# A change to a kernel

A Trainium2 kernel in raw Bass. Each change is traced through the code before it is run; then its result is given, and at the end why.

## The inputs

From the reference program:

~~~python
D_MODEL = 1024
BATCH = 1
SEQ = 256
DEPTH = 2
GRID_W = 64
HEAD_DIM = 64
NORM_EPS = 1e-6
RW_HEADS = 8
RW_DIM = RW_HEADS * HEAD_DIM
DECAY_RANK = 64
ICLR_RANK = 64
GATE_RANK = 128
RWKV_GN_EPS = 64e-5
RW_IN = 3 * RW_DIM + DECAY_RANK + ICLR_RANK + GATE_RANK
ATT_HEADS = 8
ATT_KV_HEADS = 2
ATT_DIM = ATT_HEADS * HEAD_DIM
ATT_KV_DIM = ATT_KV_HEADS * HEAD_DIM
ATT_IN = ATT_DIM + 2 * ATT_KV_DIM
Q_BLOCK = 128
ROPE_THETA = 10000.0
E_IN = RW_IN + ATT_IN
GLA_HEADS = 4
GLA_DK = D_MODEL // 2
GLA_DV = D_MODEL
GLA_DKH = GLA_DK // GLA_HEADS
GLA_DVH = GLA_DV // GLA_HEADS
GLA_GATE_RANK = 16
GLA_GATE_NORM = 16.0
GLA_CHUNK = 64
O_IN = 2 * GLA_DK + GLA_DV + GLA_GATE_RANK + GLA_DV
D_FF = 2816
N_EXPERTS = 8
TOP_K = 2
D_FF_EXPERT = 3584
MOE_BLOCK = 128
N_EVEN = (DEPTH + 1) // 2
N_ODD = DEPTH // 2
kernel_name = 'hybrid_rwkv7_gqa_gla_moe_encoder'
~~~

The reference program's inputs, by name, type and shape:

~~~text
x: float32 [1, 256, 1024]
e_norm1: float32 [1, 1024]
e_w_in: float32 [1, 1024, 2560]
e_shift_mu: float32 [1, 1792]
e_w0_f: float32 [1, 512]
e_w_up_f: float32 [1, 64, 512]
e_w0_b: float32 [1, 512]
e_w_up_b: float32 [1, 64, 512]
e_a0_f: float32 [1, 512]
e_a_up_f: float32 [1, 64, 512]
e_a0_b: float32 [1, 512]
e_a_up_b: float32 [1, 64, 512]
e_g_up: float32 [1, 128, 512]
e_k_k: float32 [1, 512]
e_k_a: float32 [1, 512]
e_r_k: float32 [1, 512]
e_gn_w: float32 [1, 512]
e_gn_b: float32 [1, 512]
e_q_norm: float32 [1, 64]
e_k_norm: float32 [1, 64]
e_w_out: float32 [1, 1024, 1024]
e_norm2: float32 [1, 1024]
e_ffn_gate: float32 [1, 1024, 2816]
e_ffn_up: float32 [1, 1024, 2816]
e_ffn_down: float32 [1, 2816, 1024]
o_norm1: float32 [1, 1024]
o_w_in: float32 [1, 1024, 3088]
o_gate_up_f: float32 [1, 16, 512]
o_gate_bias_f: float32 [1, 512]
o_gate_up_b: float32 [1, 16, 512]
o_gate_bias_b: float32 [1, 512]
o_out_norm: float32 [1, 256]
o_w_out: float32 [1, 1024, 1024]
o_norm2: float32 [1, 1024]
o_router: float32 [1, 1024, 8]
o_exp_gate: float32 [1, 8, 1024, 3584]
o_exp_up: float32 [1, 8, 1024, 3584]
o_exp_down: float32 [1, 8, 3584, 1024]
~~~

## The kernel

This version passes the check below. Parts that the changes do not touch are left out, as marked.

~~~python
import concourse.bass as bass
from concourse import mybir
from contextlib import ExitStack
import numpy as np
D, S = 1024, 256
P = 128
KT = D // P
TT = S // P
HD = 64
RW = 512
RT = RW // P
C = 64
# ... lines 13 to 17 left out
E = 8
FE = 3584
FET = FE // P
CAP = 96
# ... lines 22 to 25 left out
GROUP = 3
# ... lines 27 to 64 left out
W_LO = W_HI + 2 * GROUP * D
N_SCRATCH = W_LO + 2 * GROUP * D
TOP = 229344
# ... lines 68 to 71 left out
def program(nc, io):
# ... lines 73 to 76 left out
    mul, add, sub = ALU.mult, ALU.add, ALU.subtract
# ... lines 78 to 80 left out
    def sem(name):
        return ctx.enter_context(nc.semaphore(name))
    with ctx:
        ring = sb("ring", [P, RING, GROUP * D])
        xT = sb("xT", [P, KT, S])
# ... lines 86 to 91 left out
        ps = [ctx.enter_context(nc.psum_tensor(f"bank{i}", [P, 512], f32)) for i in range(8)]
# ... lines 93 to 101 left out
        def area(at, *shape):
            n = int(np.prod(shape))
            v = scratch[:, at:at + n]
            if len(shape) == 1:
                return v
            names = "abcde"[:len(shape)]
            return v.rearrange(f"p ({' '.join(names)}) -> p {' '.join(names)}", **dict(zip(names, shape)))
        def two(b, n=2):
            return ps[b][:, :].rearrange("p (a b) -> p a b", a=n)
        def parts(name, at, shape):
            return tuple(nc.alloc_sbuf_tensor_at(f"{name}_{part}", [P] + shape, f32r, offset=TOP - 4 * (N_SCRATCH - a))
                         for part, a in zip(("high", "low"), at))
        x_split = parts("x", (X_HI, X_LO), [KT, S])
        w_split = parts("w", (W_HI, W_LO), [2, GROUP * D])
        def high_part(dst, src):
            return nc.scalar.activation(dst, src, ACT.Copy)
        def low_part(dst, src, high):
            return nc.vector.tensor_tensor(dst, src, high.bitcast(f32), sub)
# ... lines 120 to 123 left out
        ident = cst("ident")
        consts_loaded, rest_loaded, x_loaded = sem("consts_loaded"), sem("rest_loaded"), sem("x_loaded")
        slot_loaded = [sem(f"slot_loaded{i}") for i in range(RING)]
        back_loaded = [sem(f"back_loaded{i}") for i in range(RING)]
        front_high, back_high, front_split, back_split = (sem(n) for n in ("front_high", "back_high", "front_split", "back_split"))
        tile_done = sem("tile_done")
        x_high_ready, x_split_ready = sem("x_high_ready"), sem("x_split_ready")
        dve_order, act_order = sem("dve_order"), sem("act_order")
        squares_ready, sum_ready, rstd_ready, xn_ready = (sem(n) for n in ("squares_ready", "sum_ready", "rstd_ready", "xn_ready"))
# ... lines 133 to 141 left out
        def load_group(sp, g, src):
# ... lines 143 to 146 left out
            else:
                sp.dma_start(ring[:, g % RING, 0:2 * D], src[:, 0:2 * D]).then_inc(slot_loaded[g % RING], 16)
                sp.dma_start(ring[:, g % RING, 2 * D:], src[:, 2 * D:]).then_inc(back_loaded[g % RING], 16)
# ... lines 150 to 161 left out
        def split_high(act, g, free=None):
# ... lines 163 to 165 left out
            for n in range(GROUP):
                high_part(piece(w_split[0], g % 2, n), piece(ring, g % RING, n)).then_inc(back_high if n == 2 else front_high, 1)
# ... lines 168 to 178 left out
        def x_high(act, src, pairs=range(4), ready=None):
            for j in pairs:
                if ready:
                    ready(j)
                high_part(x_split[0][:, 2 * j:2 * j + 2], src[:, 2 * j:2 * j + 2]).then_inc(x_high_ready, 1)
        def x_low(dve, m, src, pairs=range(4), before=0):
            for i, j in enumerate(pairs):
                dve.wait_ge(x_high_ready, 4 * m + before + i + 1)
                two_tiles = slice(2 * j, 2 * j + 2)
                low_part(x_split[1][:, two_tiles], src[:, two_tiles], x_split[0][:, two_tiles]).then_inc(x_split_ready, 1)
# ... lines 189 to 204 left out
        def norm_scale(dve, n, gain):
            dve.wait_ge(rstd_ready, n + 1)
            for k in range(KT):
                nc.vector.scalar_tensor_tensor(xn[:, k], xT[:, k], par(gain, k), rstd[:, :], mul, mul).then_inc(xn_ready, 1)
        def norm_scale_split(dve, n, gain, m):
            dve.wait_ge(rstd_ready, n + 1)
            for j in range(4):
                for k in (2 * j, 2 * j + 1):
                    nc.vector.scalar_tensor_tensor(xn[:, k], xT[:, k], par(gain, k), rstd[:, :], mul, mul).then_inc(xn_ready, 1)
# ... lines 214 to 228 left out
        x_transposed, xT_ready, proj_copied = (sem(n) for n in ("x_transposed", "xT_ready", "proj_copied"))
        with nc.Block(no_gpsimd_drain=True) as block:
            @block.sync
            def _(sp):
                for t in range(TT):
                    sp.dma_start(x_tok[:, t], io["x"][t * P:(t + 1) * P, :]).then_inc(x_loaded, 16)
                first = CONST["cos"][0]
                sp.dma_start(const[:, 0:first], io["const"][:, 0:first]).then_inc(consts_loaded, 16)
                sp.dma_start(param[:, :], io["param"]).then_inc(consts_loaded, 16)
                for g in range(RING):
                    load_group(sp, g, stream[g])
                    if g == 1:
                        sp.dma_start(const[:, first:], io["const"][:, first:]).then_inc(rest_loaded, 16)
                        sp.dma_start(small[:, :], io["small"]).then_inc(rest_loaded, 16)
                load_ahead(sp, G_IN0, G_IN0 + N_IN0 - 1)
            @block.tensor
            def _(pe):
# ... lines 246 to 275 left out
            def _(act):
                act.wait_ge(consts_loaded, 32)
                split_high(act, 0)
                norm_rstd(act, 0)
                x_high(act, xn, ready=xn_pair(act, 0))
                split_high(act, 1)
                for j in range(10):
                    g = (2 * j + 1) // GROUP + 2
                    if g < N_IN0 and g > (2 * j - 1) // GROUP + 2:
                        split_high(act, g, GROUP * (g - 1))
                    act.wait_ge(tile_done, 2 * j + 2)
                    if j < 7:
                        dst = proj[:, 2 * j:2 * j + 2, 1:S + 1]
                    elif j < 9:
                        dst = qk[:, 2 * (j - 7):2 * (j - 7) + 2]
                    else:
                        nc.scalar.activation(qk[:, 4], ps[j % 4][:, 0:S], ACT.Copy)
                        nc.scalar.activation(v_tok.rearrange("p t n -> p (t n)"), ps[j % 4][:, S:2 * S], ACT.Copy)
                        break
                    nc.scalar.activation(dst, two(j % 4), ACT.Copy).then_inc(proj_copied, 1)
            @block.vector
            def _(dve):
                dve.wait_ge(consts_loaded, 32)
                for j in range(4):
                    dve.wait_ge(x_transposed, j + 1)
                    nc.vector.tensor_copy(xT[:, 2 * j:2 * j + 2], two(j)).then_inc(xT_ready, 1)
                dve.wait_ge(xT_ready, 4)
                norm_squares(dve, 0, squares0)
                split_low(dve, 0)
                norm_scale_split(dve, 0, "e_norm1", 0)
                split_low(dve, 1)
                dve_then(dve, nc.vector.memset(proj[:, :, 0:1], 0.0))
                dve_then(dve, nc.vector.memset(proj[:, :, S + 1:S + 2], 0.0))
                for j in range(7):
                    g = (2 * j + 1) // GROUP + 2
                    if g < N_IN0 and g > (2 * j - 1) // GROUP + 2:
                        split_low(dve, g)
                    dve.wait_ge(proj_copied, j + 1)
                    pair = proj[:, 2 * j:2 * j + 2]
                    dve_then(dve, nc.vector.tensor_tensor(shift_sum, pair[:, :, 0:S], pair[:, :, 2:S + 2], add))
                    dve_then(dve, nc.vector.scalar_tensor_tensor(shift_sum, shift_sum, 0.5, pair[:, :, 1:S + 1], mul, sub))
                    for i in range(2):
                        dve_then(dve, nc.vector.scalar_tensor_tensor(shifted[2 * j + i], shift_sum[:, i], par("mu", 2 * j + i),
                                                                     pair[:, i, 1:S + 1], mul, add))
# ... lines 320 to 323 left out
        (qk_sq_ready, qk_sum_ready, qk_rstd_ready, qk_normed, rotated, rope_ready, scores_ready, max_ready, exp_ready,
         probs_ready, probs_turned, turned_copied, heads_ready, heads_copied) = (
            sem(n) for n in ("qk_sq_ready", "qk_sum_ready", "qk_rstd_ready", "qk_normed", "rotated", "rope_ready", "scores_ready",
# ... lines 327 to 330 left out
        A, R, B, K = (area(at, 2, RT, S) for at in (A_, R_, B_, K_))
# ... lines 332 to 347 left out
        (low_ready, ranks_ready, sig_ready, kk_sq_ready, kk_sum_ready, kk_floor_ready, kk_scale_ready, gate_done, gate_copied,
         run_ready, scales_ready, bonus_in, bonus_sum) = (
            sem(n) for n in ("low_ready", "ranks_ready", "sig_ready", "kk_sq_ready", "kk_sum_ready", "kk_floor_ready",
                             "kk_scale_ready", "gate_done", "gate_copied", "run_ready", "scales_ready", "bonus_in", "bonus_sum"))
        kk_sq, kk_scale = run[:, 0], run[:, 1]
        with nc.Block(no_gpsimd_drain=True) as block:
            @block.vector
            def _(dve):
# ... lines 356 to 372 left out
                nc.vector.tensor_tensor(rope_flat, rope_flat, sq_qk, add).then_inc(rope_ready, 1)
# ... lines 374 to 443 left out
            def _(act):
# ... lines 445 to 462 left out
                for n in range(2):
                    nc.scalar.activation(halves(gate, n), two(6 + n), ACT.Copy).then_inc(gate_copied, 1)
# ... lines 465 to 472 left out
                def copy_turned(u):
# ... lines 474 to 476 left out
                    nc.scalar.activation(probs_t[:, u % 2], two(4 + u % 2), ACT.Copy).then_inc(turned_copied, 1)
                def copy_heads(i):
                    act.wait_ge(heads_ready, 2 * i + 2)
                    nc.scalar.activation(yT[:, 4 + i], ps[6 + i % 2][:, 0:S], ACT.Copy).then_inc(heads_copied, 1)
# ... lines 481 to 501 left out
            def _(pe):
# ... lines 503 to 584 left out
        (grams_ready, grams_taken_dve, grams_taken_act, w_ready, w_copied, u_ready, u_copied, y_ready, y_taken, s_ready,
         state_ready) = (sem(n) for n in names)
        inverse_ready = [sem(f"inverse_ready{q}") for q in range(2)]
        product_ready = [sem(f"product_ready{q}") for q in range(2)]
        product_masked = [sem(f"product_masked{q}") for q in range(2)]
        blocks_ready = [sem(f"blocks_ready{q}") for q in range(2)]
# ... lines 591 to 607 left out
        with nc.Block(no_gpsimd_drain=True) as block:
            @block.tensor
            def _(pe):
# ... lines 611 to 709 left out
            def _(act):
                for s in range(0, NCH, 2):
                    for q in range(2):
                        o = slots[q]
                        for n, (name, bank) in enumerate((("MT", 1), ("Bt", 5), ("Kt", 6), ("Vt", 7))):
                            if name == "Vt" and s + q >= 2:
                                continue
                            act.wait_ge(grams_ready, gram_groups(s + q) + bank + 1)
                            if name == "MT":
                                act.wait_ge(grams_ready, gram_groups(s + q) + 3)
                                for d in range(2):
                                    last = nc.scalar.activation(o[name][:, RT * d:RT * (d + 1)], side_by_side(1 + d)[:, :, 0], ACT.Copy)
                            else:
                                last = nc.scalar.activation(o[name], bank8(bank), ACT.Copy)
                            last.then_inc(grams_taken_act, 1)
                    for r in (s, s + 1):
                        act.wait_ge(w_ready, r + 1)
                        nc.scalar.activation(W, bank8(4), ACT.Copy).then_inc(w_copied, 1)
                        act.wait_ge(u_ready, r + 1)
                        nc.scalar.activation(U, bank8(5), ACT.Copy).then_inc(u_copied, 1)
            @block.vector
            def _(dve):
# ... lines 732 to 742 left out
                for s in range(0, NCH, 2):
                    for q in range(2):
# ... lines 745 to 755 left out
                        nc.vector.tensor_tensor(o["XT"], o["XT"], eye, add).then_inc(inverse_ready[q], 1)
# ... lines 757 to 767 left out
                            nc.vector.tensor_tensor(dirs(slots[q]["P"]), dirs(bank8(4 * q)), both(f"level{LEVELS[n]}"), mul)\
# ... lines 769 to 787 left out
        (mean_ready, centred, var_ready, y_rstd_ready, gated) = (
            sem(n) for n in ("mean_ready", "centred", "var_ready", "y_rstd_ready", "gated"))
        with nc.Block(no_gpsimd_drain=True) as block:
            @block.tensor
            def _(pe):
                for n in range(2):
                    nc.tensor.matmul(ps[n][:, :], cst("headsum"), halves(yA, n), start=True, stop=True).then_inc(mean_ready, 1)
                for n in range(2):
                    pe.wait_ge(centred, n + 1)
                    nc.tensor.matmul(ps[2 + n][:, :], cst("headsum"), halves(y_sq, n), start=True, stop=True).then_inc(var_ready, 1)
            @block.scalar
            def _(act):
                split_high(act, G_OUT0)
                x_high(act, yT, (2, 3))
                for n in range(2):
                    act.wait_ge(var_ready, n + 1)
                    act_then(act, nc.scalar.activation(halves(y_rstd, n), two(2 + n), ACT.Ln, scale=1.0 / HD, bias=par("gn_eps")))
                for n in range(2):
                    nc.scalar.activation(halves(y_rstd, n), halves(y_rstd, n), ACT.Exp, scale=-0.5).then_inc(y_rstd_ready, 1)
                x_high(act, yT, (0, 1), lambda j: act.wait_ge(gated, j + 1))
            @block.vector
            def _(dve):
                for n in range(2):
                    dve.wait_ge(mean_ready, n + 1)
                    dve_then(dve, nc.vector.scalar_tensor_tensor(halves(yA, n), two(n), -1.0 / HD, halves(yA, n), mul, add))
                    nc.vector.tensor_tensor(halves(y_sq, n), halves(yA, n), halves(yA, n), mul).then_inc(centred, 1)
                split_low(dve, G_OUT0)
                x_low(dve, 1, yT, (2, 3))
                for n in range(2):
                    dve.wait_ge(y_rstd_ready, n + 1)
                    y = halves(yA, n)
                    dve_then(dve, nc.vector.tensor_tensor(y, y, halves(y_rstd, n), mul))
                    for i in (2 * n, 2 * n + 1):
                        dve_then(dve, nc.vector.tensor_scalar(yA[:, i], yA[:, i], par("gn_w", i), par("gn_b", i), mul, add))
                    dve_then(dve, nc.vector.tensor_tensor(y, y, halves(bonus, n), add))
                    nc.vector.tensor_tensor(y, y, halves(gate, n), mul).then_inc(gated, 1)
                for n in range(2):
                    x_low(dve, 1, yT, (n,), 2 + n)
        out_added = sem("out_added")
# ... lines 827 to 837 left out
        def add_out(dve, use, first_tile, squares):
            for n in range(4):
                dve.wait_ge(tile_done, first_tile + 2 * n + 2)
                x = xT[:, 2 * n:2 * n + 2]
                nc.vector.tensor_tensor(x, x, two(n), add).then_inc(out_added, 1)
                dve.wait_ge(out_added, 8 * use + n + 1)
# ... lines 844 to 848 left out
        (acc_zero, pair_done, silu_ready, product_done, hidden_high, hidden_ready, down_done) = (
            sem(n) for n in ("acc_zero", "pair_done", "silu_ready", "product_done", "hidden_high", "hidden_ready", "down_done"))
        with nc.Block(no_gpsimd_drain=True) as block:
            @block.sync
            def _(sp):
                load_ahead(sp, G_IN0 + N_IN0 - 1, G_FFN + FT)
            @block.tensor
            def _(pe):
# ... lines 857 to 886 left out
            def _(act):
                split_high(act, G_OUT0 + 1)
                split_high(act, G_OUT0 + 2, T_OUT0 + 3)
                def pair_high(j, i=0):
                    g = G_FFN + j
                    act.wait_ge(slot_loaded[g % RING], i * 16 + 16 * (g // RING + 1))
                    for n in range(2):
                        high_part(piece(w_split[0], g % 2, n), piece(ring, g % RING, n)).then_inc(front_high, 1)
                def down_high(j):
                    g = G_FFN + j
                    high_part(piece(w_split[0], g % 2, 2), piece(ring, g % RING, 2)).then_inc(back_high, 1)
                def hidden(t, j):
# ... lines 899 to 901 left out
                    high_part(hidden_split[0][:, j % 2], hidden_f[:, j % 2]).then_inc(hidden_high, 1)
# ... lines 903 to 922 left out
            def _(dve):
# ... lines 924 to 932 left out
                def down_low(t, j):
                    g = G_FFN + j
                    dve.wait_ge(back_high, t + (G_FFN + 1))
                    low_part(piece(w_split[1], g % 2, 2), piece(ring, g % RING, 2), piece(w_split[0], g % 2, 2)).then_inc(back_split, 1)
                def hidden(t, j):
# ... lines 938 to 940 left out
                    low_part(hidden_split[1][:, j % 2], hidden_f[:, j % 2], hidden_split[0][:, j % 2]).then_inc(hidden_ready, 1)
# ... lines 942 to 945 left out
                dve.wait_ge(out_added, 4)
# ... lines 947 to 958 left out
                for n in range(4):
                    x = xT[:, 2 * n:2 * n + 2]
                    nc.vector.tensor_tensor(x, x, two(n), add).then_inc(out_added, 1)
# ... lines 962 to 969 left out
        (gates_loaded, low1_ready, proj1_copied, low1_copied, z_ready, z_copied) = (
            sem(n) for n in ("gates_loaded", "low1_ready", "proj1_copied", "low1_copied", "z_ready", "z_copied"))
# ... lines 972 to 974 left out
        abs_ready, log_ready, run1_ready, scales1_ready, qk1_ready = (
            sem(n) for n in ("abs_ready", "log_ready", "run1_ready", "scales1_ready", "qk1_ready"))
# ... lines 977 to 980 left out
        with nc.Block(no_gpsimd_drain=True) as block:
            @block.sync
            def _(sp):
                sp.dma_start(gate_up, io["gate_up"]).then_inc(gates_loaded, 16)
                load_ahead(sp, G_FFN + FT, G_OUT1)
            @block.tensor
            def _(pe):
# ... lines 988 to 1028 left out
            def _(act):
# ... lines 1030 to 1034 left out
                nc.scalar.activation(low1[0:GRANK, :], ps[4][0:GRANK, 0:S], ACT.Copy).then_inc(low1_copied, 1)
# ... lines 1036 to 1071 left out
            def _(dve):
                dve.wait_ge(out_added, 8)
# ... lines 1074 to 1114 left out
        (outputs_zero, k1_turned, k1_copied, att_ready, att_taken, att_masked, add1_ready, states_ready, o_ready, o_sq_ready, o_rstd_ready,
         o_scaled, o_turned, mixed1) = (
            sem(n) for n in ("outputs_zero", "k1_turned", "k1_copied", "att_ready", "att_taken", "att_masked", "add1_ready", "states_ready", "o_ready",
                             "o_sq_ready", "o_rstd_ready", "o_scaled", "o_turned", "mixed1"))
        with nc.Block(no_gpsimd_drain=True) as block:
            @block.vector
            def _(dve):
# ... lines 1122 to 1137 left out
                for s in range(3):
                    for n in range(4):
# ... lines 1140 to 1143 left out
                        if s == 0:
                            nc.vector.tensor_tensor(new, two(4 + n), scale, mul).then_inc(states_ready, 1)
# ... lines 1146 to 1164 left out
            def _(act):
                for n in range(4):
                    act.wait_ge(k1_turned, n + 1)
                    nc.scalar.activation(K_tok[:, n // 2, n % 2], ps[2 + n][:, :].rearrange("p (h n) -> p h n", h=GH), ACT.Copy)\
                        .then_inc(k1_copied, 1)
                for t in range(TT):
                    for h in range(GH):
                        act.wait_ge(o_ready, 2 * t + h // 2 + 1)
                        nc.scalar.activation(o_tok[:, t, h], ps[2 * t + h // 2][:, (h % 2) * S:(h % 2 + 1) * S], ACT.Square,
                                             accum_out=o_stats[:, 0, t, h:h + 1]).then_inc(o_sq_ready, 1)
                for t in range(TT):
                    act.wait_ge(o_sq_ready, GH * TT)
                    act_then(act, nc.scalar.activation(o_stats[:, 1, t], o_stats[:, 0, t], ACT.Ln, scale=1.0 / (2 * P), bias=par("eps")))
                for t in range(TT):
                    nc.scalar.activation(o_stats[:, 1, t], o_stats[:, 1, t], ACT.Exp, scale=-0.5).then_inc(o_rstd_ready, 1)
                split_high(act, G_OUT1)
                x_high(act, yT, ready=lambda j: act.wait_ge(mixed1, j + 1))
            @block.tensor
            def _(pe):
                pe.wait_ge(qk1_ready, 2)
                for t in range(TT):
                    for d in range(2):
                        for h in range(GH):
                            for b in range(2):
                                c = slice((2 * t + b) * C, (2 * t + b + 1) * C)
                                last = nc.tensor.matmul(bank8(t)[C * b:C * (b + 1), GH * d + h], K1[:, d, h, c], Q1[:, d, h, c], start=True, stop=True)
                    last.then_inc(att_ready, 1)
                for n in range(4):
                    for h in range(GH):
                        last = nc.tensor.transpose(ps[2 + n][:, h * P:(h + 1) * P], K1[:, n % 2, h, (n // 2) * P:(n // 2 + 1) * P], ident)
# ... lines 1195 to 1213 left out
                for s in range(3):
                    for n in range(4):
                        d = n // 2
                        c = s if d == 0 else NCH - 1 - s
                        rows = slice(C * (c % 2), C * (c % 2 + 1))
# ... lines 1219 to 1229 left out
                for t in range(TT):
                    for j in range(GH):
                        pe.wait_ge(o_scaled, GH * t + j + 1)
                        for v in range(2):
                            last = nc.tensor.transpose(ps[4 + j][:, v * S + t * P:v * S + (t + 1) * P], o_tok[:, t, j, v * P:(v + 1) * P], ident)
                        if t:
                            last.then_inc(o_turned, 1)
        w_moe = io["w_moe"].rearrange("e t p n -> (e t) p n")
        N_MOE = E * FET
        def load_front(sp, tile, g, split):
            sp.wait_ge(front_split, split)
            sp.dma_start(ring[:, g % RING, 0:2 * D], w_moe[bass.ds(tile, 1), :, 0:2 * D].rearrange("a p n -> (a p) n"))\
                .then_inc(slot_loaded[g % RING], 16)
        def load_back(sp, tile, g, split):
            sp.wait_ge(back_split, split)
            sp.dma_start(ring[:, g % RING, 2 * D:], w_moe[bass.ds(tile, 1), :, 2 * D:].rearrange("a p n -> (a p) n"))\
                .then_inc(back_loaded[g % RING], 16)
        def front_high_part(act, g, n, turns):
            if n == 0:
                act.wait_ge(slot_loaded[g % RING], (turns + (g // RING + 1)) * 16)
            high_part(piece(w_split[0], g % 2, n), piece(ring, g % RING, n)).then_inc(front_high, 1)
        def back_high_part(act, g, turns):
            act.wait_ge(back_loaded[g % RING], (turns + ((g - G_MOE) // RING + 1)) * 16)
            high_part(piece(w_split[0], g % 2, 2), piece(ring, g % RING, 2)).then_inc(back_high, 1)
        def front_low_part(dve, g, n, tiles):
            dve.wait_ge(front_high, tiles * 2 + (2 * g + n + 1))
            last = low_part(piece(w_split[1], g % 2, n), piece(ring, g % RING, n), piece(w_split[0], g % 2, n))
            if n:
                last.then_inc(front_split, 1)
        def back_low_part(dve, g, tiles):
            dve.wait_ge(back_high, tiles + (g + 1))
            low_part(piece(w_split[1], g % 2, 2), piece(ring, g % RING, 2), piece(w_split[0], g % 2, 2)).then_inc(back_split, 1)
        squares3 = area(0, KT, S)
        x_tok1 = area(0, TT, D)
        logits, top_idx_f = area(11264, TT, E), area(11280, TT, E)
        top = area(11296, TT, E)
        top_idx = sb("top_idx", [P, TT, E], u32)
        gap = area(11312, 4, TT)
        chosen, weight, hot = area(11328, TT, E), area(11344, TT, E), area(11360, 2, TT, E)
# ... lines 1269 to 1276 stand in the diff
                load_ahead(sp, G_OUT1, G_MOE)
                load_front(sp, RING, G_MOE + RING, G_MOE + 1)
                load_front(sp, RING + 1, G_MOE + RING + 1, G_MOE + 2)
                load_back(sp, RING, G_MOE + RING, G_MOE + 1)
            @block.tensor
# ... lines 1282 to 1287 stand in the diff
                        last = nc.tensor.matmul(ps[4][:, t * E:(t + 1) * E], xn[:, k, t * P:(t + 1) * P], sml("router")[:, k * E:(k + 1) * E],
# ... lines 1289 to 1294 stand in the diff
                pe.wait_ge(chosen_ready, 1)
                nc.tensor.matmul(ps[5][:, 0:E], cst("before"), chosen[:, 0], start=True, stop=True)
                nc.tensor.matmul(ps[5][:, E:2 * E], cst("ones"), chosen[:, 0], start=True, stop=False)
                nc.tensor.matmul(ps[5][:, E:2 * E], cst("before"), chosen[:, 1], start=False, stop=True)
                nc.tensor.matmul(ps[5][:, 2 * E:3 * E], cst("ones"), chosen[:, 0], start=True, stop=False)
                nc.tensor.matmul(ps[5][:, 2 * E:3 * E], cst("ones"), chosen[:, 1], start=False, stop=True).then_inc(ranks1_ready, 1)
            @block.scalar
            def _(act):
                split_high(act, G_OUT1 + 1)
                split_high(act, G_OUT1 + 2, T_OUT1 + 3)
                act.wait_ge(tile_done, T_OUT1 + 2 * GROUP)
                for n in range(2):
# ... lines 1307 to 1312 stand in the diff
                nc.scalar.activation(gap[:, 1], gap[:, 0], ACT.Exp).then_inc(gap_exp, 1)
                for n in range(4):
                    act.wait_ge(turned1, n + 1)
                    nc.scalar.activation(x_tok1[:, n // 2, (n % 2) * 512:(n % 2 + 1) * 512], ps[n][:, :], ACT.Copy).then_inc(tok1_copied, 1)
            @block.vector
            def _(dve):
# ... lines 1319 to 1327 left out
                dve.wait_ge(logits_ready, 1)
                dve_then(dve, nc.vector.tensor_copy(logits.rearrange("p t e -> p (t e)"), ps[4][:, 0:TT * E]))
# ... lines 1330 to 1333 left out
                nc.vector.tensor_tensor(gap[:, 0], top[:, :, 1], top[:, :, 0], sub).then_inc(gap_ready, 1)
# ... lines 1335 to 1337 left out
                nc.vector.tensor_tensor(chosen, hot[:, 0], hot[:, 1], add).then_inc(chosen_ready, 1)
                dve.wait_ge(gap_exp, 1)
                dve_then(dve, nc.vector.tensor_scalar(gap[:, 2], gap[:, 1], 1.0, None, add))
                dve_then(dve, nc.vector.reciprocal(gap[:, 2], gap[:, 2]))
                dve_then(dve, nc.vector.tensor_tensor(gap[:, 3], gap[:, 1], gap[:, 2], mul))
                for t in range(TT):
                    dve_then(dve, nc.vector.tensor_scalar(weight[:, t], hot[:, 0, t], gap[:, 2, t:t + 1], None, mul))
                    dve_then(dve, nc.vector.scalar_tensor_tensor(weight[:, t], hot[:, 1, t], gap[:, 3, t:t + 1], weight[:, t], mul, add))
                dve.wait_ge(ranks1_ready, 1)
                dve_then(dve, nc.vector.tensor_copy(rank.rearrange("p t e -> p (t e)"), ps[5][:, 0:2 * E]))
                dve_then(dve, nc.vector.tensor_copy(counts, ps[5][:, 2 * E:3 * E]))
                dve_then(dve, nc.vector.tensor_reduce(most, counts, AX, ALU.max))
                for p in range(PASSES):
# ... lines 1351 to 1369 stand in the diff
            def __init__(self, p):
                self.p, self.tiles0, self.e0 = p, N_MOE * p, E * p
                self.g0 = G_MOE + self.tiles0
        def all_passes(eng, body):
# ... lines 1374 to 1377 left out
        def moe_loads(sp, at):
# ... lines 1379 to 1387 left out
                for j in range(RING):
                    turn(i, j)
            for j in range(RING - 1):
                turn(N_MOE // RING - 1, j)
# ... lines 1392 to 1405 stand in the diff
                    for t in range(TT):
                        last = nc.tensor.matmul(ps[2 + n][:, (k % 4) * CAP:(k % 4 + 1) * CAP], x_tok1[:, t, k * P:(k + 1) * P],
                                                place_flat[:, bass.ds(e + t * E, 1)].rearrange("p a n -> p (a n)"),
                                                start=(t == 0), stop=(t == TT - 1))
                last.then_inc(gathered, 1)
            def pair_rows(t, rows):
                g = g0 + t
                w = tile_pair(g)
                for k in rows:
                    last = split_product(ps[4 + t % 2][0:CAP, 0:2 * P],  (slots_split[0][:, k], slots_split[1][:, k]),
# ... lines 1416 to 1418 left out
            def pair(e, at_tile, t, turned=True):
# ... lines 1420 to 1423 left out
                pair_rows(t, range(3, KT)).then_inc(pair_e_done, 1)
            def turn(e, at_tile, t):
                pe.wait_ge(hidden_e_ready, e * FET + at_tile + (tiles0 + t + 1))
                nc.tensor.transpose(ps[6 + t % 2][:, 0:CAP], hidden_e[0:CAP, t % 2], ident[0:CAP, 0:CAP]).then_inc(turned_e, 1)
            def down(e, at_tile, t, first=False):
                w = [piece(v, (g0 + t) % 2, 2) for v in w_split]
                pe.wait_ge(back_split, e * FET + at_tile + (g0 + t + 1))
                pe.wait_ge(turned_ready, e * FET + at_tile + (tiles0 + t + 1))
                for n in range(2):
                    last = split_product(ps[n][0:CAP, :], (turned_split[0][:, t % 2], turned_split[1][:, t % 2]),
                                   (w[0][:, n * 512:(n + 1) * 512], w[1][:, n * 512:(n + 1) * 512]), first, False, skip_group_check=True)
                last.then_inc(down_e_done, 1)
            def scatter(e, pieces):
# ... lines 1437 to 1445 stand in the diff
                    for t in range(1, RING + 1):
                        pair(e, i * RING, t + 1)
                        down(e, i * RING, t)
                for t in range(FET - RING + 1, FET - 1):
                    pair(e, 0, t + 1)
                    down(e, 0, t)
                if not last:
                    pe.wait_ge(back_copied, 4 * (p + 1))
                    gather(e + 1, 0)
                turn(e, 0, FET - 1)
                if not last:
                    gather(e + 1, 1)
                down(e, 0, FET - 1)
# ... lines 1459 to 1465 stand in the diff
                scatter(e, (2, 3))
                if not last:
                    down(e + 1, 0, 0, first=True)
            pe.wait_ge(placed, TT * (p + 1))
            if p:
                pe.wait_ge(x_added, 4 * e0)
            for n in range(2):
                gather(0, n)
# ... lines 1474 to 1483 stand in the diff
            expert(E - 1, True)
        def moe_activations(act, at):
            p, tiles0, e0, g0 = at.p, at.tiles0, at.e0, at.g0
            def gathered_high(e):
                for n in range(2):
                    act.wait_ge(gathered, e * 2 + (2 * e0 + n + 1))
                    high_part(slots_split[0][:, 4 * n:4 * n + 4], ps[2 + n][:, 0:4 * CAP].rearrange("p (a b) -> p a b", a=4))\
                        .then_inc(slots_high, 1)
            def step(e, i, t, front=True, back=True, gather=False):
                done = e * FET + i * RING + (tiles0 + t + 1)
                act.wait_ge(pair_e_done, done)
                nc.scalar.activation(silu_e[0:CAP, t % 2], ps[4 + t % 2][0:CAP, 0:P], ACT.Silu).then_inc(silu_e_ready, 1)
# ... lines 1496 to 1498 left out
                act.wait_ge(turned_e, done)
                high_part(turned_split[0][:, t % 2], ps[6 + t % 2][:, 0:CAP]).then_inc(turned_high, 1)
                if gather:
                    gathered_high(e + 1)
                if front:
                    front_high_part(act, g0 + t + 2, 1, turns)
                if back:
                    act.wait_ge(down_e_done, done)
                    back_high_part(act, g0 + t + 1, turns)
            def expert(e, last):
# ... lines 1509 to 1519 stand in the diff
                act.wait_ge(down_e_done, tiles0 + 1)
                for n in range(2):
                    front_high_part(act, g0, n, 0)
                back_high_part(act, g0, 0)
                for n in range(2):
                    front_high_part(act, g0 + 1, n, 0)
            def back_copy(n):
                act.wait_ge(back_turned, 4 * p + n + 1)
                nc.scalar.activation(back[0:CAP, 2 * n:2 * n + 2], ps[2 + n % 2][0:CAP, :].rearrange("p (a b) -> p a b", a=2), ACT.Copy)\
                    .then_inc(back_copied, 1)
# ... lines 1530 to 1535 left out
            with act.Fori(0, E - 1) as e:
                expert(e, False)
            expert(E - 1, True)
        def moe_elementwise(dve, at):
            p, tiles0, e0, g0 = at.p, at.tiles0, at.e0, at.g0
            dve_then(dve, nc.vector.tensor_scalar(rank_p, rank, float(CAP * p), None, sub))
            for t in range(TT):
                slots_b = cst("slots").unsqueeze(1).to_broadcast([P, E, CAP])
# ... lines 1544 to 1553 stand in the diff
                for n in range(2):
                    dve.wait_ge(slots_high, e * 2 + (2 * e0 + n + 1))
                    low_part(slots_split[1][:, 4 * n:4 * n + 4], ps[2 + n][:, 0:4 * CAP].rearrange("p (a b) -> p a b", a=4),
                             slots_split[0][:, 4 * n:4 * n + 4]).then_inc(slots_ready, 1)
# ... lines 1558 to 1565 stand in the diff
                nc.vector.tensor_tensor(hidden_e[0:CAP, t % 2], silu_e[0:CAP, t % 2], ps[4 + t % 2][0:CAP, P:2 * P], mul)\
                    .then_inc(hidden_e_ready, 1)
                if front:
                    front_low_part(dve, g0 + t + 2, 0, e * FET + at_tile)
                if added is not None:
                    add_scattered(added, (0, 1))
                dve.wait_ge(turned_high, count)
                low_part(turned_split[1][:, t % 2], ps[6 + t % 2][:, 0:CAP], turned_split[0][:, t % 2]).then_inc(turned_ready, 1)
# ... lines 1574 to 1579 left out
            def expert(e, last):
                with dve.Fori(0, TURNS) as i:
                    for t in range(1, RING + 1):
                        step(e, i * RING, t)
                for t in range(1, RING):
# ... lines 1585 to 1591 stand in the diff
                    step(e + 1, 0, 0, added=e)
                add_scattered(e, (2, 3))
            if p:
                for n in range(2):
                    front_low_part(dve, g0, n, 0)
# ... lines 1597 to 1601 left out
            with dve.Fori(0, E - 1) as e:
                expert(e, False)
            expert(E - 1, True)
        with nc.Block(no_gpsimd_drain=True) as block:
            @block.sync
            def _(sp):
                all_passes(sp, moe_loads)
            @block.tensor
            def _(pe):
                all_passes(pe, moe_products)
            @block.scalar
            def _(act):
                all_passes(act, moe_activations)
# ... lines 1615 to 1639 stand in the diff
    def put(name, v):
        a, b = CONST[name]
        out[:, a:b] = v
    p = np.arange(P)
    put("ident", np.eye(P))
# ... lines 1645 to 1669 left out
    put("slots", np.arange(CAP)[None])
    put("experts", np.arange(E)[None])
# ... lines 1672 to 1676 left out
def _groups(tiles):
# ... lines 1678 to 1680 left out
    return np.ascontiguousarray(out.reshape(n, GROUP, P, D).transpose(0, 2, 1, 3)).reshape(n, P, GROUP * D)
def _hidden_groups(gate, up, down):
    n = gate.shape[1] // P
    pairs = np.stack([_tiles(gate).reshape(n, P, KT, P), _tiles(up).reshape(n, P, KT, P)], 3)
    return np.concatenate([pairs.reshape(n, P, 2 * D), down.reshape(n, P, D)], 2)
def _arrays(i):
# ... lines 1687 to 1711 left out
    puts("router", i["o_router"][0].reshape(KT, P, E).transpose(1, 0, 2).reshape(P, KT * E))
# ... lines 1713 to 1715 left out
    q = w0[:, RW_IN:RW_IN + ATT].reshape(D, 2, 4, HD).transpose(0, 2, 1, 3).reshape(D, ATT)
# ... lines 1717 to 1729 left out
def kernel(**inputs):
# ... lines 1731 to 1734 left out
    io = {n: nc.dram_tensor(f"in_{n}", a.shape, mybir.dt.float32, kind="ExternalInput").ap() for n, a in arrays.items()}
    io["out"] = nc.dram_tensor("out_y", (S, D), mybir.dt.float32, kind="ExternalOutput").ap()
# ... lines 1737 to 1739 left out
~~~

## The check

Each version is built for the chip and then run in the instruction-level simulator with its race detector on. The run must end, and the outputs must be finite and agree with the reference within bounds. A version can fail by a data race, a semaphore race, a deadlock, NaN or inf, wrong values, a read of memory that it has not written, or a refusal by the build. The simulator fills memory that was never written with NaN and refuses most reads of bytes that still belong to an earlier tile.

## Change 1, to the kernel above

~~~diff
--- before.py
+++ after.py
@@ -1269,8 +1269,10 @@
         rank, counts = area(11392, TT, E), area(11408, E)
         most = area(11416, 1)
         more = sb("more", [P, PASSES], i32)
-        (logits_ready, turned1, tok1_copied, gap_ready, gap_exp, chosen_ready, ranks1_ready, routed) = (
-            sem(n) for n in ("logits_ready", "turned1", "tok1_copied", "gap_ready", "gap_exp", "chosen_ready", "ranks1_ready", "routed"))
+        x_res = area(13504, TT, D)
+        (logits_ready, turned1, tok1_copied, gap_ready, gap_exp, chosen_ready, ranks1_ready, routed, res_turned, res_copied) = (
+            sem(n) for n in ("logits_ready", "turned1", "tok1_copied", "gap_ready", "gap_exp", "chosen_ready", "ranks1_ready", "routed",
+                             "res_turned", "res_copied"))
         with nc.Block(no_gpsimd_drain=True) as block:
             @block.sync
             def _(sp):
@@ -1282,6 +1284,11 @@
             def _(pe):
                 project_out(pe, G_OUT1, T_OUT1, 4)
                 norm_sum(pe, 3, squares3)
+                for n in range(4):
+                    pe.wait_ge(out_added, 8 + 2 * (n // 2) + 2)
+                    for k in range(4 * (n // 2), 4 * (n // 2) + 4):
+                        last = nc.tensor.transpose(ps[n][:, (k % 4) * P:(k % 4 + 1) * P], xT[:, k, (n % 2) * P:(n % 2 + 1) * P], ident)
+                    last.then_inc(res_turned, 1)
                 for t in range(TT):
                     for k in range(KT):
                         pe.wait_ge(xn_ready, 3 * KT + k + 1)
@@ -1289,6 +1296,7 @@
                                                 start=(k == 0), stop=(k == KT - 1))
                 last.then_inc(logits_ready, 1)
                 for n in range(4):
+                    pe.wait_ge(res_copied, n + 1)
                     for k in range(4 * (n % 2), 4 * (n % 2) + 4):
                         last = nc.tensor.transpose(ps[n][:, (k % 4) * P:(k % 4 + 1) * P], xn[:, k, (n // 2) * P:(n // 2 + 1) * P], ident)
                     last.then_inc(turned1, 1)
@@ -1307,6 +1315,9 @@
                     front_high_part(act, G_MOE, n, 0)
                 back_high_part(act, G_MOE, 0)
                 norm_rstd(act, 3)
+                for n in range(4):
+                    act.wait_ge(res_turned, n + 1)
+                    nc.scalar.activation(x_res[:, n % 2, (n // 2) * 512:(n // 2 + 1) * 512], ps[n][:, :], ACT.Copy).then_inc(res_copied, 1)
                 for n in range(2):
                     front_high_part(act, G_MOE + 1, n, 0)
                 act.wait_ge(gap_ready, 1)
@@ -1351,19 +1362,19 @@
                     last = nc.vector.tensor_scalar(more[:, p:p + 1], most, float(CAP * p), None, ALU.is_gt)
                 last.then_inc(routed, 1)
         place = area(2048, TT, E, CAP)
-        placed_weight = area(3584, TT, E, CAP)
         back = area(5120, E, S)
+        back_now = nc.alloc_sbuf_tensor_at("back_now", [P, S], f32r, offset=TOP - 4 * (N_SCRATCH - 3584))
         silu_e, hidden_e = area(7168, 2, P), area(7168 + 2 * P, 2, P)
-        y_slot = area(7680, D)
+        y_split = parts("y", (11456, 11456 + D), [D])
         slots_split = parts("slots", (9216, 9216 + KT * CAP), [KT, CAP])
         turned_split = parts("turned", (9216 + 2 * KT * CAP, 9216 + (2 * KT + 2) * CAP), [2, CAP])
         place_flat, back_flat = area(2048, TT * E, CAP), area(5120, E * S)
-        rank_p = area(11424, TT, E)
-        (placed, weights_placed, back_turned, back_copied, gathered, slots_high, slots_ready, pair_e_done, silu_e_ready, hidden_e_ready, turned_e,
-         turned_high, turned_ready, down_e_done, y_copied, scattered, x_added) = (
-            sem(n) for n in ("placed", "weights_placed", "back_turned", "back_copied", "gathered", "slots_high", "slots_ready", "pair_e_done",
-                             "silu_e_ready", "hidden_e_ready", "turned_e", "turned_high", "turned_ready", "down_e_done", "y_copied",
-                             "scattered", "x_added"))
+        rank_p, weight_flat = area(11424, TT, E), area(11344, TT * E)
+        (placed, back_turned, back_copied, gathered, slots_high, slots_ready, pair_e_done, silu_e_ready, hidden_e_ready, turned_e,
+         turned_high, turned_ready, down_e_done, y_high, y_split_ready, scattered, x_added) = (
+            sem(n) for n in ("placed", "back_turned", "back_copied", "gathered", "slots_high", "slots_ready", "pair_e_done",
+                             "silu_e_ready", "hidden_e_ready", "turned_e", "turned_high", "turned_ready", "down_e_done", "y_high",
+                             "y_split_ready", "scattered", "x_added"))
         TURNS = FET // RING - 1
         SCATTER_BANK = [2, 3, 7, 2]
         class Pass:
@@ -1392,14 +1403,13 @@
             load_back(sp, N_MOE - 1, at.g0 + RING - 1, at.g0 + N_MOE - RING)
         def moe_products(pe, at):
             p, tiles0, e0, g0 = at.p, at.tiles0, at.e0, at.g0
-            def turn_weights(n):
-                pe.wait_ge(weights_placed, TT * (p + 1))
+            def turn_places(n):
                 if n >= 2:
                     pe.wait_ge(back_copied, 4 * p + n - 1)
                 for e in (2 * n, 2 * n + 1):
                     for t in range(TT):
                         last = nc.tensor.transpose(ps[2 + n % 2][0:CAP, (e % 2) * S + t * P:(e % 2) * S + (t + 1) * P],
-                                                   placed_weight[:, t, e], ident)
+                                                   place[:, t, e], ident)
                 last.then_inc(back_turned, 1)
             def gather(e, n):
                 for k in range(4 * n, 4 * n + 4):
@@ -1437,9 +1447,11 @@
                 for r in pieces:
                     if r == 3:
                         pe.wait_ge(x_added, e * 4 + (4 * e0 + 1))
-                    for k in (2 * r, 2 * r + 1):
-                        last = nc.tensor.matmul(ps[SCATTER_BANK[r]][:, (k % 2) * S:(k % 2 + 1) * S], y_slot[0:CAP, k * P:(k + 1) * P],
-                                                back_flat[0:CAP, bass.ds(e * S, S)], start=True, stop=True)
+                    half, t = r // 2, r % 2
+                    pe.wait_ge(y_split_ready, e * 2 + (2 * e0 + half + 1))
+                    for n in range(2):
+                        last = nc.tensor.matmul(ps[SCATTER_BANK[r]][:, :], back_now[0:CAP, t * P:(t + 1) * P],
+                                                y_split[n][0:CAP, half * 512:(half + 1) * 512], start=(n == 0), stop=(n == 1))
                     last.then_inc(scattered, 1)
             def expert(e, last):
                 with pe.Fori(0, TURNS) as i:
@@ -1459,7 +1471,6 @@
                 if not last:
                     pe.wait_ge(slots_ready, e * 2 + (2 * e0 + 4))
                     pair(e + 1, 0, 0, turned=False)
-                pe.wait_ge(y_copied, e * 2 + (2 * e0 + 2))
                 scatter(e, (0, 1))
                 if not last:
                     pair(e + 1, 0, 1)
@@ -1474,10 +1485,10 @@
             pe.wait_ge(slots_ready, 2 * e0 + 2)
             pair(0, 0, 0, turned=False)
             for n in range(2):
-                turn_weights(n)
+                turn_places(n)
             pair(0, 0, 1)
             for n in range(2, 4):
-                turn_weights(n)
+                turn_places(n)
             down(0, 0, 0, first=True)
             with pe.Fori(0, E - 1) as e:
                 expert(e, False)
@@ -1509,11 +1520,14 @@
                 with act.Fori(0, TURNS) as i:
                     for t in range(1, RING + 1):
                         step(e, i, t)
+                act.wait_ge(back_copied, 4 * (p + 1))
+                nc.scalar.activation(back_now[0:CAP, :], back_flat[0:CAP, bass.ds(e * S, S)], ACT.Copy)
                 for t in range(1, RING):
                     end = t == RING - 1
                     step(e, TURNS, t, front=not (last and t >= RING - 2), back=not (last and end), gather=end and not last)
                 act.wait_ge(down_e_done, e * FET + (tiles0 + FET + 1))
-                nc.scalar.activation(y_slot[0:CAP, 512:1024], ps[1][0:CAP, :], ACT.Copy).then_inc(y_copied, 1)
+                for n in range(2):
+                    high_part(y_split[0][0:CAP, n * 512:(n + 1) * 512], ps[n][0:CAP, :]).then_inc(y_high, 1)
                 if not last:
                     step(e + 1, 0, 0)
             if p:
@@ -1544,10 +1558,6 @@
                 dve_then(dve, nc.vector.tensor_tensor(place[:, t], slots_b, rank_p[:, t].unsqueeze(2).to_broadcast([P, E, CAP]), ALU.is_equal))
                 nc.vector.tensor_tensor(place[:, t], place[:, t], chosen[:, t].unsqueeze(2).to_broadcast([P, E, CAP]), mul)\
                     .then_inc(placed, 1)
-            dve.wait_ge(placed, TT * (p + 1))
-            for t in range(TT):
-                nc.vector.tensor_tensor(placed_weight[:, t], place[:, t], weight[:, t].unsqueeze(2).to_broadcast([P, E, CAP]), mul)\
-                    .then_inc(weights_placed, 1)
             if p == 0:
                 nc.vector.memset(area(11440, 1), 0.0).then_inc(down_e_done, 1)
             def gathered_low(e):
@@ -1558,8 +1568,10 @@
             def add_scattered(e, pieces):
                 for r in pieces:
                     dve.wait_ge(scattered, e * 4 + (4 * e0 + r + 1))
-                    x = xT[:, 2 * r:2 * r + 2]
-                    nc.vector.tensor_tensor(x, x, two(SCATTER_BANK[r]), add).then_inc(x_added, 1)
+                    half, t = r // 2, r % 2
+                    x = x_res[:, t, half * 512:(half + 1) * 512]
+                    nc.vector.scalar_tensor_tensor(x, ps[SCATTER_BANK[r]][:, :], weight_flat[:, bass.ds(e + t * E, 1)], x, mul, add)\
+                        .then_inc(x_added, 1)
             def step(e, at_tile, t, front=True, back=True, gather=False, added=None):
                 count = e * FET + at_tile + (tiles0 + t + 1)
                 dve.wait_ge(silu_e_ready, count)
@@ -1585,7 +1597,10 @@
                     end = t == RING - 1
                     step(e, TURNS * RING, t, front=not (last and t >= RING - 2), back=not (last and end), gather=end and not last)
                 dve.wait_ge(down_e_done, e * FET + (tiles0 + FET + 1))
-                nc.vector.tensor_copy(y_slot[0:CAP, 0:512], ps[0][0:CAP, :]).then_inc(y_copied, 1)
+                for n in range(2):
+                    dve.wait_ge(y_high, e * 2 + (2 * e0 + n + 1))
+                    half = slice(n * 512, (n + 1) * 512)
+                    low_part(y_split[1][0:CAP, half], ps[n][0:CAP, :], y_split[0][0:CAP, half]).then_inc(y_split_ready, 1)
                 if last:
                     add_scattered(e, (0, 1))
                 else:
@@ -1615,25 +1630,12 @@
             @block.vector
             def _(dve):
                 all_passes(dve, moe_elementwise)
-        y_tok = area(0, TT, D)
-        (result_turned, result_copied, stored) = (sem(n) for n in ("result_turned", "result_copied", "stored"))
+        stored = sem("stored")
         with nc.Block(no_gpsimd_drain=True) as block:
-            @block.tensor
-            def _(pe):
-                for n in range(4):
-                    for k in range(4 * (n % 2), 4 * (n % 2) + 4):
-                        last = nc.tensor.transpose(ps[n][:, (k % 4) * P:(k % 4 + 1) * P], xT[:, k, (n // 2) * P:(n // 2 + 1) * P], ident)
-                    last.then_inc(result_turned, 1)
-            @block.vector
-            def _(dve):
-                for n in range(4):
-                    dve.wait_ge(result_turned, n + 1)
-                    nc.vector.tensor_copy(y_tok[:, n // 2, (n % 2) * 512:(n % 2 + 1) * 512], ps[n][:, :]).then_inc(result_copied, 1)
             @block.sync
             def _(sp):
                 for t in range(TT):
-                    sp.wait_ge(result_copied, 2 * (t + 1))
-                    sp.dma_start(io["out"][t * P:(t + 1) * P, :], y_tok[:, t]).then_inc(stored, 16)
+                    sp.dma_start(io["out"][t * P:(t + 1) * P, :], x_res[:, t]).then_inc(stored, 16)
                 sp.wait_ge(stored, 32)
 def _const():
     out = np.zeros((P, N_CONST), np.float32)
~~~

### Trace

1. The diff, in order.
- Router names: `x_res = area(13504, TT, D)` covers words 13504 to 15551. The semaphores `res_turned` and `res_copied` are new.
- Router PE: four groups of transposes of `xT` into banks 0 to 3, and a `res_copied` wait before each `turned1` group.
- Router ACT: four copies from banks 0 to 3 to `x_res`.
- MoE names: `placed_weight` goes. `back_now` (f32r, 3584 to 3839), `y_split` (f32r, 11456 to 13503), `weight_flat`, `y_high` and `y_split_ready` arrive. `weights_placed`, `y_copied` and `y_slot` go.
- MoE PE: transposes `place`, and scatters token-major from `back_now` and `y_split`. The `y_copied` wait goes.
- MoE ACT: fills `back_now` and takes the high part of both y banks.
- MoE DVE: the weight placement goes, `add_scattered` multiplies by the weight, and low parts of y are taken.
- Last block: only the store of `x_res` remains.

2. Space and overlap. `y_split` ends at 11456+2048 = 13504, where `x_res` begins. `rank_p` ends at 11440 and the memset word is 11440, both below 11456. `slots_split` ends at 10752 and `turned_split` at 11136. `back_now` lies in the removed 3584..5119, between `place` (to 3583) and `back` (from 5120). The words `X_HI` and `W_HI` and the place of `xn` are in left-out lines, so whether 15551 stays clear of them cannot be formed here. `x_split` is dead once the output projection ends, and the MoE does not use it.

3. Are the residual transposes early? `pe.wait_ge(out_added, 8 + 2 * (n // 2) + 2)` gives 10, 10, 12, 12. Before this phase `out_added` holds 4+4 = 8, as `dve.wait_ge(out_added, 8)` confirms, and `add_out` with use 1 brings 9..12. Groups 0 and 1 read tiles 0..3, which are pairs 0 and 1, complete at 10. Groups 2 and 3 read tiles 4..7, complete at 12. Banks 0 and 1 were read by adds 0 and 1, and banks 2 and 3 by adds 2 and 3. The values and the bank reuse both close on that wait.

4. Does the residual layout match? Bank n holds feature half `n // 2` of token tile `n % 2`, and ACT writes `x_res[:, n % 2, (n // 2) * 512:...]`. It matches. The later `turned1` groups use bank n again after `pe.wait_ge(res_copied, n + 1)`. ACT reaches those copies after `norm_rstd(act, 3)`, whose sum PE issued before the transposes, so there is no cycle. The bank of `norm_sum` is left out. It would matter only if it were one of 0 to 3, and the printed lines do not show that.

5. Transposing `place`. The removed wait was on `weights_placed`. Before the first gather, and so before `turn_places`, PE has `pe.wait_ge(placed, TT * (p + 1))`, which covers both t. Bank 2 at n=0 and bank 3 at n=1 held gather(0); `pe.wait_ge(slots_ready, 2 * e0 + 2)` precedes. Groups 2 and 3 still wait `back_copied`. The result in column block `(e % 2) * S + t * P` is slot by token, 0 or 1. An fp32 transpose keeps it exact.

6. `back_now`: is it filled before PE reads it? ACT waits `back_copied` at 4*(p+1), its own four prologue copies, then writes 96 rows of 256 words. The copy carries no increment. Later ACT instructions carry `y_high`, DVE waits for that, DVE raises `y_split_ready`, and PE waits for that. The Trainium skill's "PSUM — Partial Sum Buffer" states that the ScalarE queue is strict FIFO, and `y_high` sits on engine instructions, not on a nop. The chain holds.

7. Is `back_now` overwritten under a running scatter? For e=1, ACT writes after the TURNS loop. In that loop each step waits `down_e_done` at `done`. At t=1, i=0, p=0 that is 28+2 = 30. The memset supplies 1 and expert 0 supplies 28, so 30 requires down(1,0,0). PE issues that down after `scatter(0,(2,3))`. The skill's "TensorE: Matmul & The Clock Gate" has matmuls complete in program order, so those scatters have finished. The same wait protects `y_split` on ACT, and the last-down wait protects it on DVE. In a second pass the offset `tiles0` shifts both sides equally.

8. Y banks. ACT waits for the last down, then reads bank 0 and bank 1. DVE waits `y_high` at 2e+2*e0+1, then reads bank 0; at +2 it reads bank 1. So ACT and DVE may work at once, but on different banks. Is the removed `y_copied` wait still needed for the next `down(e + 1, 0, 0, first=True)`, which overwrites banks 0 and 1? `scatter` waits `y_split_ready` at 2e+2*e0+1 for r=0,1 and +2 for r=2,3. Both halves have been split before that down. For e=0 the values are 1 and 2; for e=3, 7 and 8; for e=7, 15 and 16. Each is what DVE has incremented by then.

9. Could that wait form a cycle? DVE reaches the low parts after its last step of expert e and the last down, neither of which needs the scatter. ACT takes both highs before `step(e + 1, 0, 0)`. PE issues pair(e+1,0,0) first, waiting `slots_ready`, which both engines supplied in the last step with `gather=end`. DVE adds pieces 0 and 1 inside step(e+1,0,0), after PE scattered them, and piece 3 waits x_added 4e+1 from piece 0. No cycle closes.

10. Scatter banks 2, 3, 7, 2. Each piece writes 512 fp32 words, one whole bank, with start on n=0 and stop on n=1, in one group. Piece 0 follows the gather that `slots_ready` released. Piece 3 waits for the read of piece 0. Bank 7 held turn 27, which is odd, and DVE finished it before `turned_ready` released the last down. Turn(e+1, 0) uses bank 6.

11. Operand rules. The stationary is `back_now` [96, 128], the moving operand is [96, 512], and the output [128, 512]. Both inputs are f32r and written under f32r tensors by ACT or DVE. The fused add has one PSUM tensor, one SBUF tensor, and a [128,1] SBUF scalar, so the VectorE single-PSUM-input rule holds. All start at partition 0. `back_now` matters here because it gives the 0/1 operand an f32r writer. A tensor `y_high` beside a semaphore `y_high` repeats what `parts("slots", ...)` does with the semaphore `slots_high`, so the names need not clash.

12. Values. `half, t = r // 2, r % 2` picks output tokens t and features half*512. The weight at `e + t * E` in `area(11344, TT * E)` is `weight[:, t, e]`, written in the router block and never overwritten by a printed MoE line. Since place is 0 or 1, weighting after the scatter equals weighting before. High plus low carries y, and unfilled slots select nothing. x_res accumulates on DVE alone, with PE's waits between experts.

13. Last block. SP stores `x_res[:, t]` with no wait. The DVE writes belong to the preceding Block. The removed block also began with PE reading `xT` at once, and the headsum block reads `yA` so; the Block boundary supplies the order. Layout `io["out"][t*P...]` is token-major, like x_res. The waits on `result_turned` and `result_copied` left with their producers.

14. Weighing. No printed line yields a fault. The riskiest new access is the rewriting of `back_now` while PE may still scatter, and ACT's `act.wait_ge(down_e_done, done)` in the loop closes it. What remains open is the unseen scratch map above 13504 and the bank of `norm_sum`. The forecast is a pass.

Verdict before the run: it passes the check (chance of passing: 77 in 100).

### Result

The version passed the check. It also gave the right result on a Trainium2 chip.

## Why change 1 passed

A near version failed with a data race:

~~~text
RaceCondition: Single-core race (core 0)
WRITE(back_now_6143) without proper synchronization with prior op READ(back_now_6143) which is PE instruction #6018, but this WRITE is only synchronized with PE instructions through #6001.
Prior Instruction I-6949 :  PE Matmult out=[dt.float32@bank7_set:[[512, 128], [1, 512]]] in=[dt.float32r@y_low_6145_set+512:[[1024, 96], [1, 512]], dt.float32r@back_now_6143_set:[[256, 96], [1, 128]]] start_tensor_calc=False stop_tensor_calc=True tile_size=(128, 128) tile_position=(0, 0)  update:S[scattered]++1
[cut]
~~~

From that version to this one:

~~~diff
--- before.py
+++ after.py
@@ -1518,9 +1518,9 @@
                     back_high_part(act, g0 + t + 1, turns)
             def expert(e, last):
-                act.wait_ge(back_copied, 4 * (p + 1))
-                nc.scalar.activation(back_now[0:CAP, :], back_flat[0:CAP, bass.ds(e * S, S)], ACT.Copy)
                 with act.Fori(0, TURNS) as i:
                     for t in range(1, RING + 1):
                         step(e, i, t)
+                act.wait_ge(back_copied, 4 * (p + 1))
+                nc.scalar.activation(back_now[0:CAP, :], back_flat[0:CAP, bass.ds(e * S, S)], ACT.Copy)
                 for t in range(1, RING):
                     end = t == RING - 1
~~~

The version could most easily have broken where ACT refills `back_now` for the next expert while PE still reads it. In `expert(e, False)` PE issues `scatter(e, (2, 3))` and then `down(e + 1, 0, 0, first=True)`.

In the near version the copy stood before the `Fori`. The last `down_e_done` wait before it, in `step(e + 1, 0, 0)`, asks for 29 at e=0, p=0. The memset gives 1 and expert 0's downs give 28, so that wait proves no scatter. The `pair_e_done` and `turned_e` waits also concern PE work ahead of pieces 2 and 3.

The message fits this. The prior read is a matmul into bank7, `SCATTER_BANK[2]`, with `y_low` at +512 and `start_tensor_calc=False`: piece 2, second product. ACT was synchronized only through PE #6001, and the read is #6018.

In this version the copy follows the `Fori`. There expert 1's first step meets `act.wait_ge(down_e_done, done)` with 28+0+1+1 = 30. That count needs `down(1, 0, 0)`, which PE issues after both scatter groups, and matmuls complete in program order (Trainium skill, "TensorE: Matmul & The Clock Gate"). The deciding rule, that a write must be ordered after the last read, comes from the message; the counts come from the code.

The trace in hindsight. The forecast was right. Step 7 decided it: it named the refill of `back_now` under a running scatter and closed it with the count 30, recounted as 1+28+1. Step 6 carries the unsignalled copy to `y_high` by ACT's FIFO queue. The pass shows that the checker accepts this order, and the chip run gave right values. Steps 2 and 4 left open the scratch map above word 13504 and the bank of `norm_sum`, both on left-out lines. The result shows no fault there that the check or the chip run met.

To carry over. When a single buffer is refilled per loop turn on one engine and read by matmuls on another, count the waits before the refill and check that one of them needs the final read itself or a matmul issued after it. Moving the refill ahead of a loop can leave that wait one count short.
